# A change to a kernel

A Trainium2 kernel in Tile. Each change is traced through the code before it is run; then its result is given, and at the end why.

## The inputs

From the reference program:

~~~python
D_MODEL = 1024
BATCH = 1
SEQ = 512
DEPTH = 1
SSM_HEADS = 16
SSM_HEAD_DIM = 64
SSM_WIDTH = SSM_HEADS * SSM_HEAD_DIM
SSM_GROUPS = 2
SSM_STATE = 128
SSM_CONV = 4
SSM_CHUNK = 256
SSM_CONV_WIDTH = SSM_WIDTH + 2 * SSM_GROUPS * SSM_STATE
MLA_HEADS = 8
MLA_Q_RANK = 384
MLA_KV_RANK = 256
MLA_NOPE_DIM = 128
MLA_ROPE_DIM = 64
MLA_V_DIM = 128
MLA_WIDTH = MLA_HEADS * MLA_V_DIM
MIX_WIDTH = SSM_WIDTH + MLA_WIDTH
ATTN_BLOCK = 128
ROPE_THETA = 10000.0
IN_SPLITS = (SSM_WIDTH, SSM_CONV_WIDTH, SSM_HEADS, MLA_Q_RANK, MLA_KV_RANK, MLA_ROPE_DIM)
IN_WIDTH = sum(IN_SPLITS)
PEER_HEADS = 8
PEER_N_KEYS = 128
PEER_N_EXPERTS = PEER_N_KEYS ** 2
PEER_HALF_DIM = 128
PEER_TOPK = 16
PEER_TOKEN_BLOCK = 128
DEEPNORM_ALPHA = (2.0 * DEPTH) ** 0.25
DEEPNORM_BETA = (8.0 * DEPTH) ** -0.25
NORM_EPS = 1e-5
kernel_name = 'hybrid_ssd_mla_peer_block'
~~~

The reference program's inputs, by name, type and shape:

~~~text
x: float32 [1, 512, 1024]
ln_in_g: float32 [1024]
ln_in_b: float32 [1024]
w_in: float32 [1, 1024, 3280]
conv_w: float32 [1, 4, 1536]
conv_b: float32 [1, 1536]
dt_bias: float32 [1, 16]
a_log: float32 [1, 16]
d_skip: float32 [1, 16]
ssm_norm_g: float32 [1, 1024]
q_norm_g: float32 [1, 384]
w_q_b: float32 [1, 384, 1536]
kv_norm_g: float32 [1, 256]
w_kv_b: float32 [1, 256, 2048]
w_out: float32 [1, 2048, 1024]
ln_mix_g: float32 [1, 1024]
ln_mix_b: float32 [1, 1024]
w_query: float32 [1, 1024, 2048]
sub_keys: float32 [1, 8, 2, 128, 128]
u_table: float32 [1, 16384, 1024]
v_table: float32 [1, 16384, 1024]
ln_ffn_g: float32 [1, 1024]
ln_ffn_b: float32 [1, 1024]
~~~

## The kernel

This version passes the check below. Parts that the changes do not touch are left out, as marked.

~~~python
import math
from contextlib import ExitStack
import numpy as np
import concourse.bass as bass
import concourse.tile as tile
from concourse import mybir
from concourse._compat import with_exitstack
F32 = mybir.dt.float32
F32R = mybir.dt.float32r
F16 = mybir.dt.float16
BF16 = mybir.dt.bfloat16
I32 = mybir.dt.int32
U32 = mybir.dt.uint32
AF = mybir.ActivationFunctionType
OP = mybir.AluOpType
AX = mybir.AxisListType
PSUM = bass.MemoryType.PSUM
DRAM = bass.MemoryType.DRAM
S = 512
D = 1024
NB = 4
EPS = 1e-5
ALPHA = 2.0 ** 0.25
# ... lines 24 to 30 stand in the diff
C_SIN = C_COS + 512
C_END = C_SIN + 512
S_NT, S_NU, S_IO, S_IA, S_END = 0, 128, 256, 384, 640
P_CW, P_CB, P_LG, P_LB, P_QG, P_KG, P_SG, P_END = 0, 48, 60, 68, 76, 79, 81, 89
DBG = {}
@with_exitstack
def tile_block(ctx: ExitStack, tc: tile.TileContext, I, out):
    nc = tc.nc
    ctx.enter_context(tc.manual_schedule())
    V, A, T, G = nc.vector, nc.scalar, nc.tensor, nc.gpsimd
    opened = []
    def dump(name, ap):
        if name in DBG:
            nc.sync.dma_start(DBG[name], ap)
    def pool(name, bufs=1, **kw):
        p = tc.alloc_tile_pool(name=name, bufs=bufs, **kw)
        opened.append(p)
        return p
    def close(*ps):
        for p in ps:
            opened.remove(p)
            p.release()
    def mm3(ps, lh, ll, rh, rl, start, stop):
        T.matmul(ps, lh, rh, start=start, stop=False)
        T.matmul(ps, lh, rl, start=False, stop=False)
        T.matmul(ps, ll, rh, start=False, stop=stop)
    class Stream:
        def __init__(self, p, name, srcs, shape, raw=2, la=1, lo=None):
            self.lo = lo or (lambda n: V)
            self.p, self.name, self.srcs, self.shape, self.rawb, self.la = p, name, srcs, shape, raw, la
# ... lines 61 to 67 stand in the diff
        def splits(self, m):
            while self.ns < min(m, len(self.srcs)):
# ... lines 70 to 77 stand in the diff
                self.ns += 1
                self.loads(n + 1 + self.rawb)
        def get(self, n):
            self.w.pop(n - 1, None)
            self.splits(n + 1 + self.la)
            return self.w[n]
    def rsqrt(p, v, shape, tag):
        a = p.tile(shape, F32, name=tag + "a", bufs=2)
        b = p.tile(shape, F32, name=tag + "b", bufs=2)
        y = p.tile(shape, F32, name=tag + "y", bufs=2)
        V.tensor_scalar(a.bitcast(U32), v.bitcast(U32), 1, None, op0=OP.logical_shift_right)
        V.tensor_scalar(y.bitcast(U32), a.bitcast(U32), -1.0, float(0x5F3759DF), op0=OP.mult, op1=OP.add)
        for _ in range(3):
# ... lines 91 to 94 left out
    def norm_stats(p, t, tag):
        st = p.tile([128, 2, 6], F32, name=tag + "st", bufs=2)
        mv = p.tile([128, 2], F32, name=tag + "mv", bufs=2)
        ve = p.tile([128, 1], F32, name=tag + "ve", bufs=2)
# ... lines 99 to 105 left out
    C = cs2.tile([128, C_END], F32, name="C")
    PAR = cs2.tile([128, P_END], F32, name="PAR")
    HR = cs2.tile([128, 48], F32, name="HR")
    ident = cst.tile([128, 128], F32, name="ident")
    iotaE = cst.tile([128, 128, 8], F16, name="iotaE")
    iaE = cst.tile([128, 16, 16], F16, name="iaE")
    tri = C[:, C_TRI:C_TRI + 128]
    cosT = C[:, C_COS:C_COS + 512]
    sinT = C[:, C_SIN:C_SIN + 512]
    idb = cs2.tile([128, 128], BF16, name="idb")
    nt4 = cs2.tile([128, 4, 128], BF16, name="nt4")
    nub = cs2.tile([128, 128], BF16, name="nub")
    ones = cs2.tile([128, 128], F32, name="ones")
    def rows(t, i):
        nc.sync.dma_start(t, bass.AP(tensor=I["rows"].tensor, offset=I["rows"].offset + i * D,
                                       ap=[[0, 128], [D, 2], [1, D]]))
# ... lines 122 to 131 stand in the diff
    ssd = pool("ssd", side="right")
    ssw = pool("ssw", side="right")
    psA = pool("psA", bufs=4, space=PSUM)
    psB = pool("psB", bufs=4, space=PSUM)
    pa = lambda: psA.tile([128, 512], F32, name="pa")
# ... lines 137 to 154 stand in the diff
    ve4 = lnp.tile([128, NB], F32, name="ve4")
    for b in range(NB):
        st6 = lnp.tile([128, 2, 6], F32, name="st6", bufs=2)
        for i in range(2):
            V.bn_stats(st6[:, i], XH[:, b, i * 512:(i + 1) * 512])
        V.bn_aggr(mv4[:, b], st6.rearrange("p a b -> p (a b)"))
    V.tensor_scalar(ve4, mv4[:, :, 1], EPS, None, op0=OP.add)
    rs4 = rsqrt(lnp, ve4, [128, NB], "l0")
    nm4 = lnp.tile([128, NB], F32, name="nm4")
# ... lines 164 to 171 left out
        ps = pa() if k % 2 else pb()
# ... lines 173 to 175 left out
        A.activation(ht, ps, AF.Identity, bias=PAR[:, P_LB + k:P_LB + k + 1], scale=PAR[:, P_LG + k:P_LG + k + 1])
# ... lines 177 to 187 left out
    close(lnp)
    xs = ssd.tile([128, NB, D], F32, name="xs")
    btok = ssd.tile([128, NB, 2, 128], F32, name="btok")
    bcT = ssd.tile([128, 4, S], F32, name="bcT")
    kd = lat.tile([128, S], F32, name="kd")
    qlh = lat.tile([128, 3, S], F32R, name="qlh")
    qll = lat.tile([128, 3, S], F32R, name="qll")
    kvh = lat.tile([128, 2, S], F32R, name="kvh")
    kvl = lat.tile([128, 2, S], F32R, name="kvl")
# ... lines 197 to 203 stand in the diff
        for k in range(8):
            mm3(ps, h[:, k], l[:, k], HH[:, k], HL[:, k], k == 0, k == 7)
        return ps
    cu, co = {}, {}
    def conv_a(i, ps):
        c = i - 1
        u = wk.tile([128, S + 3], F32, name="cu", bufs=2)
        a = wk.tile([128, S], F32, name="ca", bufs=3)
# ... lines 212 to 223 left out
            o = wk.tile([128, S], F32, name="co", bufs=2)
        A.activation(o, a, AF.Silu)
        co[i] = o
    def conv_c(i):
# ... lines 228 to 230 left out
        ps = pb()
        for c in range(NB):
            T.transpose(ps[:, c * 128:(c + 1) * 128], o[:, c * 128:(c + 1) * 128], ident)
        pv = ps.rearrange("p (c t) -> p c t", c=NB)
# ... lines 235 to 246 left out
        ps = pb()
# ... lines 248 to 258 left out
        V.tensor_scalar(d, e, 2.0, None, op0=OP.add)
        V.reciprocal(r, d)
        V.tensor_tensor(e, e, r, op=OP.mult)
        V.tensor_tensor(d, e, e, op=OP.mult)
# ... lines 263 to 266 left out
        V.scalar_tensor_tensor(r, r, 2.0, e, op0=OP.mult, op1=OP.mult)
        V.scalar_tensor_tensor(dtt, x, 0.0, r, op0=OP.max, op1=OP.add)
        V.scalar_tensor_tensor(aa, dtt, -1.0, nA[:, None, :].to_broadcast([128, NB, 16]), op0=OP.mult, op1=OP.mult)
        yield
        af = aa.rearrange("p c h -> p (c h)")
        ps = pb()
# ... lines 273 to 278 left out
        A.activation(f(eac), f(nac), AF.Exp, scale=-1.0)
# ... lines 280 to 325 left out
    def ssd_y(c, g):
        y = xs[:, c]
        for q in (2 * g, 2 * g + 1):
            pd = pb()
            for h in range(4):
                hh = q * 4 + h
                T.matmul(pd[:, h * 128:(h + 1) * 128], SD["de"][:, hh],
                         SD["xdt"][:, (hh // 2) * 128:(hh // 2 + 1) * 128], start=True, stop=True)
            pv = bass.AP(tensor=pd.tensor, offset=pd.offset, ap=[pd.ap[0], [256, 2], [192, 2], [1, 64]])
            yv = y[:, q * 256:(q + 1) * 256].rearrange("p (a b q) -> p a b q", a=2, b=2)
            V.tensor_tensor(yv, yv, pv, op=OP.add)
    def ssd_s(c):
# ... lines 338 to 348 left out
    def gate(c):
        y = xs[:, c]
        V.tensor_tensor(y, y, zt[:, c], op=OP.mult)
        sc = ssw.tile([128, D], F32, name="xdw")
        A.activation(sc, y, AF.Square, accum_out=ssq[:, c:c + 1])
    def gate2(cs):
        n = len(cs)
        v = ssw.tile([128, n], F32, name=f"gv{n}", bufs=2)
        V.tensor_scalar(v, ssq[:, cs[0]:cs[0] + n], 1.0 / 1024, EPS, op0=OP.mult, op1=OP.add)
        rs = rsqrt(ssw, v, [128, n], f"rq{n}")
        for i, c in enumerate(cs):
            if i % 2:
# ... lines 361 to 366 stand in the diff
        if i == 0:
            A.activation(kd[0:80], ps[0:80], AF.Copy)
        else:
            conv_a(i, ps)
        if i >= 2:
# ... lines 372 to 379 stand in the diff
    conv_c(11)
    ssd_a(0, 1)
    work = {0: [(conv_c, 12), (ssd_x, 0)], 1: [(ssd_y, 0, 0), (ssd_y, 0, 1)],
# ... lines 383 to 391 stand in the diff
    for n in range(8):
# ... lines 393 to 460 stand in the diff
    ML = mix.tile([128, 16, S], F32R, name="ML")
    for k in range(8):
        ps = pa()
        for c in range(NB):
            T.transpose(ps[:, c * 128:(c + 1) * 128], xs[:, c, k * 128:(k + 1) * 128], ident)
        g = PAR[:, P_SG + k:P_SG + k + 1]
        A.activation(MH[:, k], ps, AF.Copy, scale=g)
        V.scalar_tensor_tensor(ML[:, k], ps, g, MH[:, k], op0=OP.mult, op1=OP.subtract)
    close(ssw)
# ... lines 470 to 620 stand in the diff
    close(lat)
    close(psP)
    close(psO)
# ... lines 624 to 651 stand in the diff
                cs = slice(e * 512, (e + 1) * 512)
                mm3(acc[b, e], MH[:, k, bs], ML[:, k, bs], h[:, cs], l[:, cs], k == 0, k == 15)
    def ln_mix(b, acc):
        t = lnq.tile([128, D], F32, name="xm", bufs=2)
        for e in range(2):
# ... lines 657 to 665 stand in the diff
        bs = slice(b * 128, (b + 1) * 128)
        for e in range(2):
            ps = px()
# ... lines 669 to 695 stand in the diff
                    scb[b] = px()
                T.matmul(scb[b][:, (m % 4) * 128:(m % 4 + 1) * 128], q[:, e * 128:(e + 1) * 128], SK[:, m],
# ... lines 698 to 705 stand in the diff
            for g in gs:
                V.max(val[:, g, 0:8], src(g))
# ... lines 708 to 714 stand in the diff
            for g in gs:
                V.max_index(idx[:, g, 8:16], val[:, g, 8:16], t2[g])
            yield len(gs) * 5 * (0.065 + w * 0.00105)
# ... lines 718 to 764 stand in the diff
        ps = pw()
        for e in range(3):
            T.transpose(ps[:, e * 128:(e + 1) * 128], ijg[:, e].rearrange("p h k -> p (h k)"), ident)
        ijT = gb.tile([128, 2, 128], F16, name="ijT", bufs=2)
        gT = gb.tile([128, 2, 128], F16, name="gT", bufs=2)
        A.activation(ijT.rearrange("p a b -> p (a b)"), ps[:, 0:256], AF.Copy)
        A.activation(gT[:, 0], ps[:, 256:384], AF.Copy, scale=GSC)
        V.scalar_tensor_tensor(gT[:, 1], ps[:, 256:384], GSC, gT[:, 0], op0=OP.mult, op1=OP.subtract)
        yield 0.4
        bc = [128, 128, 8]
        for g in range(16):
# ... lines 776 to 786 left out
            for hf in range(2):
# ... lines 788 to 792 left out
                q0 = (t0 + hf * 4) % 64
# ... lines 794 to 798 left out
        yield 0.1
    acc0, acc1 = {}, {}
    def pump(g, us):
        if g is None:
            return False
        while us > 0:
            c = next(g, None)
            if c is None:
# ... lines 807 to 865 stand in the diff
    close(psX)
    psV = pool("psV", space=PSUM)
    va = [[psV.tile([128, 512], F32, name=f"va{b}{e}") for e in range(2)] for b in range(3)]
    vst = pool("vst")
    vs = Stream(vst, "vs", [I["v"][i * 128:(i + 1) * 128, :] for i in range(128)], [128, 1024], raw=2)
    gt = {}
    def load_g(q):
        if q < 32 and q not in gt:
            gt[q] = vst.tile([128, NT // 64, 4, 64], F32, name="gt", bufs=2)
            nc.sync.dma_start(gt[q], gsp[:, :, q * 4:(q + 1) * 4, :].rearrange("b j i t -> j b i t"))
    PP = {}
    def v_prep(c):
# ... lines 878 to 881 left out
        P = vst.tile([128, NT], F32, name="P", bufs=2)
# ... lines 883 to 887 left out
        V.tensor_tensor(Pl, P, Ph, op=OP.subtract)
# ... lines 889 to 909 left out
        ijg = IJG.pop(3)
# ... lines 911 to 944 left out
        V.tensor_tensor(ac[0], ac[0], ac[1], op=OP.add)
        V.scalar_tensor_tensor(ac[0], x3, ALPHA, ac[0], op0=OP.mult, op1=OP.add)
# ... lines 947 to 949 left out
    fill = gather()
# ... lines 951 to 979 left out
        mv, rs = norm_stats(fin, t, "lf")
# ... lines 981 to 986 left out
def _host(inp):
# ... lines 988 to 993 left out
    wf = np.concatenate(cols, 1)
# ... lines 995 to 1008 left out
    c0 = np.zeros((128, S_END), f)
# ... lines 1010 to 1020 left out
    c[rot % 64, C_RK + r] = 1
    inv = (10000.0 ** (-np.arange(32) / 32.0)).astype(f)
    ang = (np.arange(S, dtype=f)[:, None] * inv).astype(np.float64)
    c[:, C_COS:C_COS + 512] = np.tile(np.cos(ang).T.astype(f), (4, 1))
    c[:, C_SIN:C_SIN + 512] = np.tile(np.concatenate([-np.sin(ang).T, np.sin(ang).T]).astype(f), (2, 1))
    o["cst"] = c
    wqb = a["w_q_b"][0].reshape(3, 128, 4, 2, 192)
    wkv = a["w_kv_b"][0].reshape(2, 128, 4, 2, 256)
    parts = []
# ... lines 1030 to 1041 stand in the diff
    o["u"] = u
    o["v"] = a["v_table"][0]
    return {k: np.ascontiguousarray(v, dtype=v.dtype) for k, v in o.items()}
def kernel(**inputs):
    import concourse.bacc as bacc
    from concourse.bass_utils import run_bass_kernel_spmd
    arrays = _host(inputs)
    nc = bacc.Bacc("TRN2", target_bir_lowering=False, num_devices=1)
    ins = {k: nc.dram_tensor(k, v.shape, mybir.dt.from_np(v.dtype), kind="ExternalInput").ap() for k, v in arrays.items()}
# ... lines 1051 to 1055 left out
~~~

## The check

Each version is built for the chip and then run in the instruction-level simulator with its race detector on. The run must end, and the outputs must be finite and agree with the reference within bounds. A version can fail by a data race, a semaphore race, a deadlock, NaN or inf, wrong values, a read of memory that it has not written, or a refusal by the build. The simulator fills memory that was never written with NaN and refuses most reads of bytes that still belong to an earlier tile. Tile gives a tile its slot at its first write; tiles of one tag take their slots in the order in which the code first writes them, while other ready work may be reordered; a deadlock over slots is found when the kernel is built.

## Change 1, to the kernel above

~~~diff
--- before.py
+++ after.py
@@ -24,7 +24,7 @@
 NEG = -1.0e30
 SCALE = 192.0 ** -0.5
 NT = 384
-LEAD = 31
+LEAD = 29
 GSC = 2.0 ** 14
 C_TRI, C_PQ, C_DK, C_RK = [i * 128 for i in range(4)]
 C_COS = 512
@@ -61,7 +61,7 @@
             self.raw, self.w, self.nl, self.ns = {}, {}, 0, 0
         def loads(self, m):
             while self.nl < min(m, len(self.srcs)):
-                t = self.p.tile(self.shape, F32, name=self.name + "r", bufs=self.rawb)
+                t = self.p.tile(self.shape, F32, name=self.name + "r", bufs=self.rawb)[:, :self.srcs[self.nl].shape[-1]]
                 nc.sync.dma_start(t, self.srcs[self.nl])
                 self.raw[self.nl] = t
                 self.nl += 1
@@ -70,8 +70,9 @@
                 n = self.ns
                 self.loads(n + 1)
                 r = self.raw.pop(n)
-                h = self.p.tile(self.shape, F32R, name=self.name + "h", bufs=self.la + 1)
-                l = self.p.tile(self.shape, F32R, name=self.name + "l", bufs=self.la + 1)
+                w = r.shape[-1]
+                h = self.p.tile(self.shape, F32R, name=self.name + "h", bufs=self.la + 1)[:, :w]
+                l = self.p.tile(self.shape, F32R, name=self.name + "l", bufs=self.la + 1)[:, :w]
                 A.activation(h, r, AF.Copy)
                 self.lo(n).tensor_tensor(l, r, h, op=OP.subtract)
                 self.w[n] = (h, l)
@@ -122,10 +123,10 @@
     dram = pool("dram", space=DRAM)
     xsp = dram.tile([NB, 128, D], F32, name="xsp")
     gsp = dram.tile([NT // 64, 128, 128, 64], F32, name="gsp")
+    wst = pool("wst")
     hp = pool("hp")
     HH = hp.tile([128, 8, S], F32R, name="HH")
     HL = hp.tile([128, 8, S], F32R, name="HL")
-    wst = pool("wst")
     xres = pool("xres")
     XH = xres.tile([128, NB, D], F32, name="XH")
     lat = pool("lat", side="right")
@@ -137,18 +138,39 @@
     pb = lambda: psB.tile([128, 512], F32, name="pb")
     zt = ssd.tile([128, NB, D], F32, name="zt")
     lnp = pool("lnp")
+    items, lo_eng = [], []
+    def plan(srcs, eng=None):
+        items.extend(srcs)
+        lo_eng.extend([eng or V] * len(srcs))
+    wo_ = [I["wo"][k] for k in range(16)]
+    wqn_ = [I["wqn"][k * 128:(k + 1) * 128, e * 1024:(e + 1) * 1024] for e in range(2) for k in range(8)]
+    ut_ = [I["ut"][i] for i in range(128)]
+    plan([I["wf"][i] for i in range(13)] + [I["wz"][i] for i in range(8)] + [I["wf"][i] for i in range(13, 18)])
+    plan([I["wqkv"][p][:, o:o + n] for p in range(4) for o, n in ((0, 896), (896, 640), (1536, 640))])
+    plan(wo_)
+    plan(wo_[:4])
+    plan(wqn_, G)
+    plan(wo_[4:], G)
+    plan(wo_)
+    plan([I["wqr"][m] for m in range(16)], G)
+    plan(ut_[:LEAD], G)
+    plan(wqn_, G)
+    plan(ut_[LEAD:])
+    win = Stream(wst, "wi", items, [128, 1024], raw=2, lo=lambda n: lo_eng[n])
+    cnt = [0]
+    def item():
+        cnt[0] += 1
+        return win.get(cnt[0] - 1)
     for b in range(NB):
         nc.sync.dma_start(XH[:, b], I["x"][b * 128:(b + 1) * 128, :])
-        if b == 0:
-            nc.sync.dma_start(ident, I["idn"])
-            nc.sync.dma_start(PAR, I["fpar"])
+    nc.sync.dma_start(ident, I["idn"])
+    nc.sync.dma_start(PAR, I["fpar"])
+    win.loads(1)
     nc.sync.dma_start(C, I["cst"])
     C0 = lnp.tile([128, S_END], F32, name="C0")
     nc.sync.dma_start(C0, I["cst0"])
     nc.sync.dma_start(HR, bass.AP(tensor=I["hrow"].tensor, offset=I["hrow"].offset, ap=[[0, 128], [1, 48]]))
     rows(zt[:, 0:2], 0)
-    win = Stream(wst, "wi", [I["wf"][i] for i in range(13)] + [I["wz"][i] for i in range(8)]
-                 + [I["wf"][i] for i in range(13, 18)], [128, 1024], raw=3)
     win.loads(2)
     V.memset(ones, 1.0)
     mv4 = lnp.tile([128, NB, 2], F32, name="mv4")
@@ -197,7 +219,7 @@
     kpe = [lat.tile([128, S], F32R, name=f"kpe{i}") for i in range(4)]
     wk = pool("wk")
     def proj(i):
-        h, l = win.get(i if i < 13 else i + 8)
+        h, l = item()
         h = h.rearrange("p (k c) -> p k c", k=8)
         l = l.rearrange("p (k c) -> p k c", k=8)
         ps = pa()
@@ -361,6 +383,25 @@
                 A.activation(xs[:, c], xs[:, c], AF.Copy, scale=rs[:, i:i + 1])
             else:
                 V.tensor_scalar(xs[:, c], xs[:, c], rs[:, i:i + 1], None, op0=OP.mult)
+    def rope(pool_, px, prot, tag):
+        a = pool_.tile([128, S], F32, name=tag, bufs=2)
+        b = pool_.tile([128, S], F32, name=tag, bufs=2)
+        V.tensor_tensor(a, px, cosT, op=OP.mult)
+        V.tensor_tensor(b, prot, sinT, op=OP.mult)
+        V.tensor_tensor(a, a, b, op=OP.add)
+        return a
+    def k_rope():
+        p1, p2 = pb(), pb()
+        T.matmul(p1, C[0:64, C_DK:C_DK + 128], kd[0:64], start=True, stop=True)
+        T.matmul(p2, C[0:64, C_RK:C_RK + 128], kd[0:64], start=True, stop=True)
+        kr = rope(wk, p1, p2, "co")
+        for e in range(2):
+            a, z = slice(e * 64, e * 64 + 64), slice(64 - e * 64, 128 - e * 64)
+            h, l = kpe[2 * e], kpe[2 * e + 1]
+            V.memset(h[z].bitcast(F32), 0.0)
+            V.memset(l[z].bitcast(F32), 0.0)
+            A.activation(h[a], kr[a], AF.Copy)
+            V.tensor_tensor(l[a], kr[a], h[a], op=OP.subtract)
     dp = dt_prep()
     for i in range(13):
         ps = proj(i)
@@ -372,8 +413,10 @@
             conv_b(i - 1)
         if i >= 3:
             conv_c(i - 2)
-        if i in (1, 2, 3):
+        if i in (2, 4, 9):
             next(dp)
+        if i == 3:
+            k_rope()
         if i == 12:
             ssd_a(0, 0)
     conv_b(12)
@@ -383,9 +426,9 @@
             2: [(ssd_s, 0), (ssd_a, 1, 0)], 3: [(ssd_a, 1, 1), (ssd_x, 1)],
             4: [(ssd_off, 1), (ssd_y, 1, 0), (ssd_y, 1, 1)], 5: [(ssd_s, 1), (ssd_a, 2, 0)],
             6: [(ssd_a, 2, 1), (ssd_x, 2)], 7: [(ssd_off, 2), (ssd_y, 2, 0), (ssd_y, 2, 1)],
-            8: [(ssd_s, 2), (ssd_a, 3, 0)], 9: [(ssd_a, 3, 1), (ssd_x, 3)],
-            10: [(gate, 0), (ssd_off, 3), (ssd_y, 3, 0), (ssd_y, 3, 1)],
-            11: [(gate, 1), (gate, 2), (gate, 3)], 12: [(gate2, (0, 1, 2, 3))]}
+            8: [(ssd_s, 2), (ssd_a, 3, 0), (gate, 0)], 9: [(ssd_a, 3, 1), (ssd_x, 3), (gate, 1)],
+            10: [(ssd_off, 3), (ssd_y, 3, 0), (ssd_y, 3, 1), (gate, 2)],
+            11: [(gate, 3)], 12: [(gate2, (0, 1, 2, 3))]}
     def do(n):
         for f, *a in work[n]:
             f(*a)
@@ -393,68 +436,57 @@
         hf, kp = divmod(n, 4)
         if kp == 0:
             acc = [pa() for _ in range(4)]
-        h, l = win.get(13 + n)
+        h, l = item()
         for kk in range(2):
             k = kp * 2 + kk
             wh, wl = h[:, kk * 512:(kk + 1) * 512], l[:, kk * 512:(kk + 1) * 512]
             for b in range(NB):
                 bs = slice(b * 128, (b + 1) * 128)
                 mm3(acc[b], HH[:, k, bs], HL[:, k, bs], wh, wl, k == 0, k == 7)
-        do(n)
         if kp == 3:
             for b in range(NB):
                 A.activation(zt[:, b, hf * 512:(hf + 1) * 512], acc[b], AF.Silu)
+        do(n)
     close(wk)
+    close(xres)
     wk2 = pool("wk2")
     qraw = {}
+    pss, sqs = {}, {}
+    def lat_sum(i):
+        if i in (13, 16):
+            pss[0] = pa()
+        T.matmul(pss[0], ones, sqs.pop(i), start=i in (13, 16), stop=i in (15, 17))
+    def lat_norm(i):
+        n = 384 if i == 15 else 256
+        r = wk2.tile([128, S], F32, name="rr")
+        ve = wk2.tile([128, S], F32, name="sq", bufs=3)
+        t2 = wk2.tile([128, S], F32, name="sq", bufs=3)
+        V.tensor_scalar(ve, pss[0], 1.0 / n, EPS, op0=OP.mult, op1=OP.add)
+        A.activation(r, ve, AF.Sqrt)
+        V.reciprocal(r, r)
+        V.scalar_tensor_tensor(t2, r, -0.5, r, op0=OP.mult, op1=OP.mult)
+        V.tensor_tensor(t2, t2, ve, op=OP.mult)
+        V.scalar_tensor_tensor(r, t2, 1.5, r, op0=OP.add, op1=OP.mult)
+        lo, hi, g0, oh, ol = (0, 3, P_QG, qlh, qll) if i == 15 else (3, 5, P_KG, kvh, kvl)
+        for m in range(lo, hi):
+            V.scalar_tensor_tensor(qraw[m], qraw[m], PAR[:, g0 + m - lo:g0 + m - lo + 1], r,
+                                   op0=OP.mult, op1=OP.mult)
+            A.activation(oh[:, m - lo], qraw[m], AF.Copy)
+            V.tensor_tensor(ol[:, m - lo], qraw[m], oh[:, m - lo], op=OP.subtract)
     for i in range(13, 18):
         ps = proj(i)
-        q = qraw[i - 13] = wk2.tile([128, S], F32, name=f"qr{(i - 13) % 3}")
+        q = qraw[i - 13] = wk2.tile([128, S], F32, name=f"qr{i - 13}")
         A.activation(q, ps, AF.Copy)
-        sq = wk2.tile([128, S], F32, name="sq", bufs=2)
-        A.activation(sq, ps, AF.Square)
+        sqs[i] = wk2.tile([128, S], F32, name="sq", bufs=3)
+        A.activation(sqs[i], ps, AF.Square)
+        if i > 13:
+            lat_sum(i - 1)
+        if i == 16:
+            lat_norm(15)
         do(i - 5)
-        if i in (13, 16):
-            pss = pa()
-        T.matmul(pss, ones, sq, start=i in (13, 16), stop=i in (15, 17))
-        if i in (15, 17):
-            n = 384 if i == 15 else 256
-            r = wk2.tile([128, S], F32, name="rr")
-            ve = wk2.tile([128, S], F32, name="sq", bufs=2)
-            t2 = wk2.tile([128, S], F32, name="sq", bufs=2)
-            V.tensor_scalar(ve, pss, 1.0 / n, EPS, op0=OP.mult, op1=OP.add)
-            A.activation(r, ve, AF.Sqrt)
-            V.reciprocal(r, r)
-            V.scalar_tensor_tensor(t2, r, -0.5, r, op0=OP.mult, op1=OP.mult)
-            V.tensor_tensor(t2, t2, ve, op=OP.mult)
-            V.scalar_tensor_tensor(r, t2, 1.5, r, op0=OP.add, op1=OP.mult)
-            lo, hi, g0, oh, ol = (0, 3, P_QG, qlh, qll) if i == 15 else (3, 5, P_KG, kvh, kvl)
-            for m in range(lo, hi):
-                V.scalar_tensor_tensor(qraw[m], qraw[m], PAR[:, g0 + m - lo:g0 + m - lo + 1], r,
-                                       op0=OP.mult, op1=OP.mult)
-                A.activation(oh[:, m - lo], qraw[m], AF.Copy)
-                V.tensor_tensor(ol[:, m - lo], qraw[m], oh[:, m - lo], op=OP.subtract)
-    def rope(pool_, px, prot):
-        a = pool_.tile([128, S], F32, name="sq", bufs=2)
-        b = pool_.tile([128, S], F32, name="sq", bufs=2)
-        V.tensor_tensor(a, px, cosT, op=OP.mult)
-        V.tensor_tensor(b, prot, sinT, op=OP.mult)
-        V.tensor_tensor(a, a, b, op=OP.add)
-        return a
-    p1, p2 = pa(), pa()
-    T.matmul(p1, C[0:64, C_DK:C_DK + 128], kd[0:64], start=True, stop=True)
-    T.matmul(p2, C[0:64, C_RK:C_RK + 128], kd[0:64], start=True, stop=True)
-    kr = rope(wk2, p1, p2)
-    for e in range(2):
-        a, z = slice(e * 64, e * 64 + 64), slice(64 - e * 64, 128 - e * 64)
-        h, l = kpe[2 * e], kpe[2 * e + 1]
-        V.memset(h[z].bitcast(F32), 0.0)
-        V.memset(l[z].bitcast(F32), 0.0)
-        A.activation(h[a], kr[a], AF.Copy)
-        V.tensor_tensor(l[a], kr[a], h[a], op=OP.subtract)
+    lat_sum(17)
+    lat_norm(17)
     close(wk2)
-    close(xres)
-    close(wst)
     close(hp)
     mix = pool("mix")
     MH = mix.tile([128, 16, S], F32R, name="MH")
@@ -470,151 +502,128 @@
     close(ssd)
     close(psB)
     close(psA)
-    psS = pool("psS", bufs=4, space=PSUM)
+    psS = pool("psS", bufs=3, space=PSUM)
     psT = pool("psT", bufs=2, space=PSUM)
     psO = pool("psO", bufs=1, space=PSUM)
-    psP = pool("psP", bufs=1, space=PSUM)
+    psP = pool("psP", bufs=2, space=PSUM)
     ml = pool("ml", side="right")
-    wq = Stream(ml, "wm", [I["wqkv"][p][:, o:o + n] for p in range(4) for o, n in ((0, 1152), (1152, 1024))],
-                [128, 1152], raw=2, la=1)
-    def wq_load(st, m):
-        while st.nl < min(m, 8):
-            n = st.nl
-            w = 1152 if n % 2 == 0 else 1024
-            t = ml.tile([128, 1152], F32, name="wmr", bufs=2)
-            nc.sync.dma_start(t[:, :w], st.srcs[n])
-            if w < 1152:
-                pass
-            st.raw[n] = t
-            st.nl += 1
-    def wq_split(st, m):
-        while st.ns < min(m, 8):
-            n = st.ns
-            wq_load(st, n + 1)
-            w = 1152 if n % 2 == 0 else 1024
-            r = st.raw.pop(n)
-            h = ml.tile([128, 1152], F32R, name="wmh", bufs=2)
-            l = ml.tile([128, 1152], F32R, name="wml", bufs=2)
-            A.activation(h[:, :w], r[:, :w], AF.Copy)
-            V.tensor_tensor(l[:, :w], r[:, :w], h[:, :w], op=OP.subtract)
-            st.w[n] = (h, l)
-            st.ns += 1
-            wq_load(st, n + 3)
-    qh = ml.tile([128, 3, S], F32R, name="qh")
-    ql = ml.tile([128, 3, S], F32R, name="ql")
-    kh = ml.tile([128, 2, S], F32R, name="kh")
-    kl = ml.tile([128, 2, S], F32R, name="kl")
+    pp = lambda: psP.tile([128, 512], F32, name="pp")
     pt3 = [[ml.tile([128, 256], F32R, name=f"pt3{i}{j}") for j in range(2)] for i in range(2)]
     for i in range(2):
         for j in range(2):
             V.memset(pt3[i][j][:, 0:128].bitcast(F32), 0.0)
-    vv = {}
+    vv, QN, KN, QP, PT, MO = {}, {}, {}, {}, {}, {}
     def evac(ps, h, l):
         A.activation(h, ps, AF.Copy)
         V.tensor_tensor(l, ps, h, op=OP.subtract)
-    def mla_proj(p):
-        wq_split(wq, 2 * p + 1)
-        wh, wl = wq.w.pop(2 * p)
-        wh, wl = (x.rearrange("p (t k c) -> p t k c", t=3, k=3) for x in (wh, wl))
-        for t in range(3):
-            ps = psP.tile([128, 512], F32, name="pp")
+    def pair(nm, w=S, bufs=2):
+        return (ml.tile([128, w], F32R, name=nm + "h", bufs=bufs), ml.tile([128, w], F32R, name=nm + "l", bufs=bufs))
+    def mla_proj(h):
+        p = h // 2
+        if h % 2 == 0:
+            wh, wl = item()
+            ps = pp()
             for k in range(3):
-                mm3(ps, wh[:, t, k], wl[:, t, k], qlh[:, k], qll[:, k], k == 0, k == 2)
-            if t < 2:
-                evac(ps, qh[:, t], ql[:, t])
-            else:
-                qx = ml.tile([128, S], F32, name="qx")
-                A.activation(qx, ps, AF.Copy)
+                ks = slice(k * 128, k * 128 + 128)
+                mm3(ps, wh[:, ks], wl[:, ks], qlh[:, k], qll[:, k], k == 0, k == 2)
+            qx = ml.tile([128, S], F32, name="qx")
+            A.activation(qx, ps, AF.Copy)
+            yield
+            wh, wl = wh[:, 384:], wl[:, 384:]
+            vh = ml.tile([128, NB, 256], F32R, name="vh", bufs=2)
+            vl = ml.tile([128, NB, 256], F32R, name="vl", bufs=2)
+            for b2 in range(2):
+                ps = pp()
+                for e in range(2):
+                    b = b2 * 2 + e
+                    bs = slice(b * 128, (b + 1) * 128)
+                    for k in range(2):
+                        ks = slice(k * 256, k * 256 + 256)
+                        mm3(ps[:, e * 256:(e + 1) * 256], kvh[:, k, bs], kvl[:, k, bs], wh[:, ks], wl[:, ks],
+                            k == 0, k == 1)
+                evac(ps, vh[:, b2 * 2:b2 * 2 + 2].rearrange("p a b -> p (a b)"),
+                     vl[:, b2 * 2:b2 * 2 + 2].rearrange("p a b -> p (a b)"))
+                if b2 == 0:
+                    pr = pp()
+                    T.matmul(pr, C[:, C_PQ:C_PQ + 128], qx, start=True, stop=True)
+                    a = rope(ml, qx, pr, "rp")
+                    QP[p] = pair("qp")
+                    evac(a, *QP[p])
                 yield
-                pr = psP.tile([128, 512], F32, name="pp")
-                T.matmul(pr, C[:, C_PQ:C_PQ + 128], qx, start=True, stop=True)
-                a = rope(ml, qx, pr)
-                A.activation(qh[:, 2], a, AF.Copy)
-                V.tensor_tensor(ql[:, 2], a, qh[:, 2], op=OP.subtract)
-            if t == 0:
-                wq_split(wq, 2 * p + 2)
-            yield
-        wh, wl = wq.w.pop(2 * p + 1)
-        kw = [x[:, 0:512].rearrange("p (h k c) -> p h k c", h=2, k=2) for x in (wh, wl)]
-        vw = [x[:, 512:1024].rearrange("p (k c) -> p k c", k=2) for x in (wh, wl)]
-        for t in range(2):
-            ps = psP.tile([128, 512], F32, name="pp")
-            for k in range(2):
-                mm3(ps, kw[0][:, t, k], kw[1][:, t, k], kvh[:, k], kvl[:, k], k == 0, k == 1)
-            evac(ps, kh[:, t], kl[:, t])
-            yield
-        vh = ml.tile([128, NB, 256], F32R, name="vh", bufs=2)
-        vl = ml.tile([128, NB, 256], F32R, name="vl", bufs=2)
-        for b2 in range(2):
-            ps = psP.tile([128, 512], F32, name="pp")
-            for e in range(2):
-                b = b2 * 2 + e
-                bs = slice(b * 128, (b + 1) * 128)
-                for k in range(2):
-                    mm3(ps[:, e * 256:(e + 1) * 256], kvh[:, k, bs], kvl[:, k, bs], vw[0][:, k], vw[1][:, k],
-                        k == 0, k == 1)
-            evac(ps, vh[:, b2 * 2:b2 * 2 + 2].rearrange("p a b -> p (a b)"),
-                 vl[:, b2 * 2:b2 * 2 + 2].rearrange("p a b -> p (a b)"))
-            yield
-        vv[p] = (vh, vl)
-        wq_split(wq, 2 * p + 3)
-    PT = {}
-    def scores(h):
+            vv[p] = (vh, vl)
+        wh, wl = item()
+        ps = pp()
+        for k in range(3):
+            ks = slice(k * 128, k * 128 + 128)
+            mm3(ps, wh[:, ks], wl[:, ks], qlh[:, k], qll[:, k], k == 0, k == 2)
+        QN[h] = pair("qn")
+        evac(ps, *QN[h])
+        yield
+        ps = pp()
+        for k in range(2):
+            ks = slice(384 + k * 128, 512 + k * 128)
+            mm3(ps, wh[:, ks], wl[:, ks], kvh[:, k], kvl[:, k], k == 0, k == 1)
+        KN[h] = pair("kn")
+        evac(ps, *KN[h])
+        yield
+    def scores(h, qb):
         e = h % 2
-        for qb in range(NB):
-            n = max(256, 128 * (qb + 1))
-            qs = slice(qb * 128, (qb + 1) * 128)
-            ps = psS.tile([128, 512], F32, name="psc")
-            mm3(ps[:, :n], qh[:, e, qs], ql[:, e, qs], kh[:, e, :n], kl[:, e, :n], True, False)
-            mm3(ps[:, :n], qh[:, 2, qs], ql[:, 2, qs], kpe[2 * e][:, :n], kpe[2 * e + 1][:, :n], False, False)
-            T.matmul(ps[:, qs], idb, nub, start=False, stop=True)
-            n = 128 * (qb + 1)
-            mx = ml.tile([128, 1], F32, name="mx", bufs=4)
-            sm = ml.tile([128, 1], F32, name="sm", bufs=4)
-            V.tensor_reduce(mx, ps[:, :n], axis=AX.X, op=OP.max)
-            V.tensor_scalar(mx, mx, -SCALE, None, op0=OP.mult)
-            P = ml.tile([128, S], F32, name="P", bufs=8)
-            A.activation(P[:, :n], ps[:, :n], AF.Exp, bias=mx, scale=SCALE, accum_out=sm)
-            V.reciprocal(sm, sm)
-            V.tensor_scalar(P[:, :n], P[:, :n], sm, None, op0=OP.mult)
-            PT[h, qb] = P
-    def pv(h):
+        n = max(256, 128 * (qb + 1))
+        qs = slice(qb * 128, (qb + 1) * 128)
+        ps = psS.tile([128, 512], F32, name="psc")
+        q, k, qp = QN[h], KN[h], QP[h // 2]
+        mm3(ps[:, :n], q[0][:, qs], q[1][:, qs], k[0][:, :n], k[1][:, :n], True, False)
+        mm3(ps[:, :n], qp[0][:, qs], qp[1][:, qs], kpe[2 * e][:, :n], kpe[2 * e + 1][:, :n], False, False)
+        T.matmul(ps[:, qs], idb, nub, start=False, stop=True)
+        n = 128 * (qb + 1)
+        mx = ml.tile([128, 1], F32, name="mx", bufs=4)
+        sm = ml.tile([128, 1], F32, name="sm", bufs=4)
+        V.tensor_reduce(mx, ps[:, :n], axis=AX.X, op=OP.max)
+        V.tensor_scalar(mx, mx, -SCALE, None, op0=OP.mult)
+        P = ml.tile([128, S], F32, name="P", bufs=8)
+        A.activation(P[:, :n], ps[:, :n], AF.Exp, bias=mx, scale=SCALE, accum_out=sm)
+        V.reciprocal(sm, sm)
+        V.tensor_scalar(P[:, :n], P[:, :n], sm, None, op0=OP.mult)
+        PT[h, qb] = P
+    TT = {}
+    def p_tr(h, kb):
+        ps = psT.tile([128, 512], F32, name="pt")
+        q0 = kb * 128
+        for qb in range(kb, NB):
+            T.transpose(ps[:, qb * 128:(qb + 1) * 128], PT[h, qb][:, q0:q0 + 128], ident)
+        if kb < 3:
+            th, tl = pair("th")
+            evac(ps[:, q0:], th[:, q0:], tl[:, q0:])
+            TT[h, kb] = (th[:, q0:], tl[:, q0:], q0)
+        else:
+            th, tl = pt3[h % 2]
+            evac(ps[:, 384:], th[:, 128:], tl[:, 128:])
+            TT[h, kb] = (th, tl, 256)
+    def p_v(h, kb):
         vh, vl = vv[h // 2]
         hs = slice((h % 2) * 128, (h % 2) * 128 + 128)
-        po = psO.tile([128, 512], F32, name="po")
-        pend = None
-        for kb in (0, 1, 2, 3, 4):
-            if kb < 4:
-                ps = psT.tile([128, 512], F32, name="pt")
-                q0 = kb * 128
-                for qb in range(kb, NB):
-                    T.transpose(ps[:, qb * 128:(qb + 1) * 128], PT[h, qb][:, q0:q0 + 128], ident)
-                if kb < 3:
-                    th = ml.tile([128, S], F32R, name="th", bufs=2)
-                    tl = ml.tile([128, S], F32R, name="tl", bufs=2)
-                    evac(ps[:, q0:], th[:, q0:], tl[:, q0:])
-                    cur = (kb, th[:, q0:], tl[:, q0:], q0)
-                else:
-                    th, tl = pt3[h % 2]
-                    evac(ps[:, 384:], th[:, 128:], tl[:, 128:])
-                    cur = (kb, th, tl, 256)
-            if pend is not None:
-                k, th, tl, q0 = pend
-                mm3(po[:, q0:], vh[:, k, hs], vl[:, k, hs], th, tl, k == 0, k == 3)
-            pend = cur
-        for qb in range(NB):
-            PT.pop((h, qb))
-        evac(po, MH[:, 8 + h], ML[:, 8 + h])
+        if kb == 0:
+            MO[h] = psO.tile([128, 512], F32, name="po")
+        th, tl, q0 = TT.pop((h, kb))
+        mm3(MO[h][:, q0:], vh[:, kb, hs], vl[:, kb, hs], th, tl, kb == 0, kb == 3)
+        if kb == 3:
+            evac(MO.pop(h), MH[:, 8 + h], ML[:, 8 + h])
     for _ in mla_proj(0):
         pass
-    for h in range(8):
-        scores(h)
-        if h % 2 and h < 7:
-            for _ in mla_proj(h // 2 + 1):
-                pass
+    for h in range(9):
+        g = mla_proj(h + 1) if h < 7 else iter(())
+        for q in range(4):
+            if h < 8:
+                scores(h, q)
+            if h:
+                if q:
+                    p_v(h - 1, q - 1)
+                p_tr(h - 1, q)
+            next(g, None)
+        for _ in g:
+            pass
         if h:
-            pv(h - 1)
-    pv(7)
+            p_v(h - 1, 3)
     dump("MH", MH.bitcast(F32))
     dump("ML", ML.bitcast(F32))
     close(ml)
@@ -624,28 +633,27 @@
     close(psT)
     close(psS)
     close(cs2)
-    psU = pool("psU", bufs=2, space=PSUM)
     psX = pool("psX", bufs=2, space=PSUM)
     psW = pool("psW", bufs=4, space=PSUM)
+    psU = pool("psU", bufs=2, space=PSUM, side="right")
     px = lambda: psX.tile([128, 512], F32, name="px")
     pw = lambda: psW.tile([128, 512], F32, name="pw")
+    pu = lambda: psU.tile([128, 512], F32, name="pu")
     xt = pool("xt", side="right")
-    XTH = xt.tile([128, 8, S], F32R, name="XTH")
-    XTL = xt.tile([128, 8, S], F32R, name="XTL")
-    ust = pool("ust", side="right")
+    XTH = xt.tile([128, 8, NT], F32R, name="XTH")
+    XTL = xt.tile([128, 8, NT], F32R, name="XTL")
     rt = pool("rt", side="right")
+    X3H = rt.tile([128, 8, 128], F32R, name="X3H")
+    X3L = rt.tile([128, 8, 128], F32R, name="X3L")
     lnq = pool("lnq")
     ROW = lnq.tile([128, 2, D], F32, name="ROW")
     rows(ROW, 2)
-    wo, wqs = [I["wo"][k] for k in range(16)], [I["wqr"][k] for k in range(16)]
-    st = Stream(ust, "us", wo + wqs + wo + wqs + [I["ut"][i] for i in range(128)], [128, 1024], raw=2,
-                lo=lambda n: G if n >= 32 else V)
     hres = {}
     def load_h(b):
         hres[b] = lnq.tile([128, D], F32, name="hres", bufs=2)
         nc.sync.dma_start(hres[b], xsp[b])
-    def w_out_step(n0, acc, bl, k):
-        h, l = st.get(n0 + k)
+    def w_out_step(acc, bl, k):
+        h, l = item()
         for b in bl:
             bs = slice(b * 128, (b + 1) * 128)
             for e in range(2):
@@ -657,9 +665,8 @@
             cs = slice(e * 512, (e + 1) * 512)
             V.scalar_tensor_tensor(t[:, cs], hres[b][:, cs], ALPHA, acc[b, e], op0=OP.mult, op1=OP.add)
         mv, rs = norm_stats(lnq, t, "lm")
-        V.tensor_scalar(t, t, mv[:, 0:1], rs, op0=OP.subtract, op1=OP.mult)
-        V.tensor_tensor(t, t, ROW[:, 0], op=OP.mult)
-        V.tensor_tensor(t, t, ROW[:, 1], op=OP.add)
+        V.scalar_tensor_tensor(t, t, mv[:, 0:1], ROW[:, 0], op0=OP.subtract, op1=OP.mult)
+        V.scalar_tensor_tensor(t, t, rs, ROW[:, 1], op0=OP.mult, op1=OP.add)
         nc.sync.dma_start(xsp[b], t)
         return t
     def xt_block(b, t):
@@ -669,27 +676,28 @@
             for k in range(4):
                 T.transpose(ps[:, k * 128:(k + 1) * 128], t[:, (e * 4 + k) * 128:(e * 4 + k + 1) * 128], ident)
             pv_ = ps.rearrange("p (k c) -> p k c", k=4)
-            A.activation(XTH[:, e * 4:e * 4 + 4, bs], pv_, AF.Copy)
-            V.tensor_tensor(XTL[:, e * 4:e * 4 + 4, bs], pv_, XTH[:, e * 4:e * 4 + 4, bs], op=OP.subtract)
+            oh, ol = (X3H[:, e * 4:e * 4 + 4], X3L[:, e * 4:e * 4 + 4]) if b == 3 else \
+                (XTH[:, e * 4:e * 4 + 4, bs], XTL[:, e * 4:e * 4 + 4, bs])
+            A.activation(oh, pv_, AF.Copy)
+            V.tensor_tensor(ol, pv_, oh, op=OP.subtract)
     SK = rt.tile([128, 16, 128], F32, name="SK")
     nc.sync.dma_start(SK.rearrange("p a b -> p (a b)"), I["skT"])
     sc, scb, qT = {}, {}, {}
-    def w_query_step(n0, p, m):
+    def w_query_fm(m):
         if m < 16:
-            h, l = st.get(n0 + m)
+            h, l = item()
             h = h.rearrange("p (k c) -> p k c", k=8)
             l = l.rearrange("p (k c) -> p k c", k=8)
             ps = pw()
-            ts = slice(p * 256, (p + 1) * 256)
             for k in range(8):
-                mm3(ps[:, :256], h[:, k], l[:, k], XTH[:, k, ts], XTL[:, k, ts], k == 0, k == 7)
+                mm3(ps[:, :256], h[:, k], l[:, k], XTH[:, k, 128:384], XTL[:, k, 128:384], k == 0, k == 7)
             qT[m] = rt.tile([128, 256], F32, name="qT", bufs=2)
             A.activation(qT[m], ps[:, :256], AF.Copy)
         if m > 0:
             m -= 1
             q = qT.pop(m)
             for e in range(2):
-                b = 2 * p + e
+                b = 1 + e
                 if m == 0:
                     sc[b] = rt.tile([128, 16, 128], F32, name="sc", bufs=2)
                 if m % 4 == 0:
@@ -698,8 +706,46 @@
                          start=True, stop=True)
                 if m % 4 == 3:
                     A.activation(sc[b][:, m - 3:m + 1].rearrange("p a b -> p (a b)"), scb[b], AF.Copy)
+    def w_query_tm(b, pool_q):
+        xh = (lambda k: (X3H[:, k], X3L[:, k])) if b == 3 else \
+            (lambda k: (XTH[:, k, b * 128:(b + 1) * 128], XTL[:, k, b * 128:(b + 1) * 128]))
+        sc[b] = rt.tile([128, 16, 128], F32, name="sc", bufs=2)
+        pend = []
+        def finish(hf, q):
+            for e in range(2):
+                ps = px()
+                for k in range(4):
+                    T.transpose(ps[:, k * 128:(k + 1) * 128], q[:, (e * 4 + k) * 128:(e * 4 + k + 1) * 128], ident)
+                qt = rt.tile([128, 512], F32, name="qt", bufs=2)
+                A.activation(qt, ps, AF.Copy)
+                yield 0
+                ps = px()
+                m0 = hf * 8 + e * 4
+                for k in range(4):
+                    T.matmul(ps[:, k * 128:(k + 1) * 128], qt[:, k * 128:(k + 1) * 128], SK[:, m0 + k],
+                             start=True, stop=True)
+                A.activation(sc[b][:, m0:m0 + 4].rearrange("p a b -> p (a b)"), ps, AF.Copy)
+                yield 0
+        tail = iter(())
+        for hf in range(2):
+            acc = [pool_q(), pool_q()]
+            for k in range(8):
+                h, l = item()
+                xh_, xl_ = xh(k)
+                for e in range(2):
+                    cs = slice(e * 512, (e + 1) * 512)
+                    mm3(acc[e], xh_, xl_, h[:, cs], l[:, cs], k == 0, k == 7)
+                if k % 2:
+                    next(tail, None)
+                yield 1.3
+            q = rt.tile([128, D], F32, name="eq")
+            for e in range(2):
+                A.activation(q[:, e * 512:(e + 1) * 512], acc[e], AF.Copy)
+            tail = finish(hf, q)
+        for _ in tail:
+            yield 0.3
     TV, TI, TS, PO = {}, {}, {}, {}
-    def top16(src, w, val, idx, n, tag, rep):
+    def top16(src, w, val, idx, n):
         for g0 in range(0, n, 4):
             gs = range(g0, min(n, g0 + 4))
             t2 = {}
@@ -708,7 +754,7 @@
             for g in gs:
                 V.max_index(idx[:, g, 0:8], val[:, g, 0:8], src(g))
             for g in gs:
-                t2[g] = rt.tile([128, 256], F32, name="t2", bufs=4)[:, :w]
+                t2[g] = rt.tile([128, 128], F32, name="t2", bufs=4)[:, :w]
                 V.match_replace(t2[g], val[:, g, 0:8], src(g), NEG)
             for g in gs:
                 V.max(val[:, g, 8:16], t2[g])
@@ -718,47 +764,59 @@
     def stage1(b):
         TV[b] = rt.tile([128, 16, 16], F32, name="tv", bufs=3)
         TI[b] = rt.tile([128, 16, 16], U32, name="ti", bufs=3)
-        yield from top16(lambda g: sc[b][:, g], 128, TV[b], TI[b], 16, "t2", 1)
+        yield from top16(lambda g: sc[b][:, g], 128, TV[b], TI[b], 16)
         sc.pop(b)
     IJG = {}
     def stage2(b):
         tv = TV[b].rearrange("p (h e) a -> p h e a", e=2)
-        cand = rt.tile([128, 8, 16, 16], F32, name="cand")
-        for h in range(2):
-            hs = slice(h * 4, h * 4 + 4)
-            for hh in range(h * 4, h * 4 + 4):
-                V.tensor_tensor(cand[:, hh], tv[:, hh, 0, :, None].to_broadcast([128, 16, 16]),
-                                tv[:, hh, 1, None, :].to_broadcast([128, 16, 16]), op=OP.add)
-        yield 2.6
+        cand = rt.tile([128, 8, 88], F32, name="cand")
+        for c0, a0, na, w in ((0, 0, 1, 16), (16, 1, 3, 8), (40, 4, 12, 4)):
+            sh = [128, 8, na, w]
+            V.tensor_tensor(cand[:, :, c0:c0 + na * w].rearrange("p h (a b) -> p h a b", a=na),
+                            tv[:, :, 0, a0:a0 + na, None].to_broadcast(sh),
+                            tv[:, :, 1, None, 0:w].to_broadcast(sh), op=OP.add)
+        yield 1.0
         ts = rt.tile([128, 8, 16], F32, name="ts", bufs=2)
         po = rt.tile([128, 8, 16], U32, name="po", bufs=2)
-        yield from top16(lambda g: cand[:, g].rearrange("p a b -> p (a b)"), 256, ts, po, 8, "c2", 1)
-        ab = rt.tile([128, 2, 8, 16], U32, name="ab")
-        abf = rt.tile([128, 2, 8, 16], F16, name="abf")
-        V.tensor_scalar(ab[:, 0], po, 4, None, op0=OP.logical_shift_right)
-        V.tensor_scalar(ab[:, 1], po, 15, None, op0=OP.bitwise_and)
-        V.tensor_copy(abf, ab)
-        ti = rt.tile([128, 8, 2, 16], F16, name="tif")
-        V.tensor_copy(ti.rearrange("p h e a -> p (h e) a"), TI[b])
+        yield from top16(lambda g: cand[:, g], 88, ts, po, 8)
+        sm_ = lambda n, dt=F32: rt.tile([128, 128], dt, name=n)
+        p3, p2, pf, a1, af, b1 = sm_("p3", U32), sm_("p2", U32), sm_("pf"), sm_("a1"), sm_("af"), sm_("b1")
+        abf = rt.tile([128, 2, 128], F16, name="abf")
+        pos = po.rearrange("p h k -> p (h k)")
+        V.tensor_scalar(p3, pos, 3, None, op0=OP.logical_shift_right)
+        V.tensor_scalar(p2, pos, 2, None, op0=OP.logical_shift_right)
+        V.tensor_copy(pf, pos)
+        V.tensor_scalar(a1, p3, -1.0, 0.0, op0=OP.add, op1=OP.max)
+        V.scalar_tensor_tensor(af, p2, -6.0, a1, op0=OP.add, op1=OP.max)
+        V.tensor_scalar(a1, af, 8.0, 8.0, op0=OP.mult, op1=OP.add)
+        V.tensor_scalar(b1, af, 4.0, 24.0, op0=OP.mult, op1=OP.add)
+        V.tensor_copy(abf[:, 0], af)
+        V.tensor_tensor(a1, a1, b1, op=OP.min)
+        V.tensor_scalar(b1, af, 0.0, 8.0, op0=OP.is_equal, op1=OP.mult)
+        V.tensor_tensor(pf, pf, a1, op=OP.subtract)
+        V.tensor_tensor(abf[:, 1], pf, b1, op=OP.add)
+        ti = rt.tile([128, 2, 8, 16], F16, name="tif")
+        V.tensor_copy(ti.rearrange("p e h a -> p h e a"), TI[b].rearrange("p (h e) a -> p h e a", e=2))
+        yield 1.8
         ijg = rt.tile([128, 3, 8, 16], F32, name="ijg", bufs=2)
-        for e in range(2):
-            eq = rt.tile([128, 8, 16, 16], F16, name="eq")
-            V.tensor_tensor(eq, abf[:, e, :, None, :].to_broadcast([128, 8, 16, 16]),
-                            iaE[:, None].to_broadcast([128, 8, 16, 16]), op=OP.is_equal)
-            V.tensor_tensor(eq, eq, ti[:, :, e, :, None].to_broadcast([128, 8, 16, 16]), op=OP.mult)
-            V.tensor_reduce(ijg[:, e], eq.rearrange("p h a k -> p h k a"), axis=AX.X, op=OP.add)
-            yield 5.5
+        eq = rt.tile([128, 16, 16, 16], F16, name="eq")
+        sh = [128, 16, 16, 16]
+        abv = abf.rearrange("p e (h k) -> p (e h) k", k=16)
+        V.tensor_tensor(eq, abv[:, :, None, :].to_broadcast(sh), iaE[:, None].to_broadcast(sh), op=OP.is_equal)
+        V.tensor_tensor(eq, eq, ti.rearrange("p e h a -> p (e h) a")[:, :, :, None].to_broadcast(sh), op=OP.mult)
+        yield 6.6
+        for w in (8, 4, 2):
+            V.tensor_tensor(eq[:, :, :w], eq[:, :, :w], eq[:, :, w:2 * w], op=OP.add)
+        V.tensor_tensor(ijg[:, 0:2].rearrange("p e h k -> p (e h) k"), eq[:, :, 0], eq[:, :, 1], op=OP.add)
         d = rt.tile([128, 8, 16], F32, name="dd")
         sm = rt.tile([128, 8], F32, name="smm")
         V.tensor_tensor(d, ts, ts[:, :, 0:1].to_broadcast([128, 8, 16]), op=OP.subtract)
         A.activation(d, d, AF.Exp)
-        yield 0.5
+        yield 2.7
         V.tensor_reduce(sm, d, axis=AX.X, op=OP.add)
         V.reciprocal(sm, sm)
         V.tensor_tensor(ijg[:, 2], d, sm[:, :, None].to_broadcast([128, 8, 16]), op=OP.mult)
         IJG[b] = ijg
-        if f"ijg{b}" in DBG:
-            dump(f"ijg{b}", ijg)
         yield 0.6
     def build_g(b):
         ijg = IJG.pop(b)
@@ -807,59 +865,70 @@
                 return False
             us -= c
         return True
-    load_h(0)
-    load_h(1)
-    acc = {(b, e): pw() for b in (0, 1) for e in range(2)}
-    for k in range(16):
-        w_out_step(0, acc, (0, 1), k)
-    xm = [ln_mix(b, acc) for b in (0, 1)]
-    for b in (0, 1):
-        xt_block(b, xm[b])
-    dump("x1", xsp)
-    for m in range(17):
-        w_query_step(16, 0, m)
-    load_h(2)
-    load_h(3)
     def chain(*gs):
         for g in gs:
             yield from g
-    fill = chain(stage1(0), stage1(1))
-    acc = {(b, e): pw() for b in (2, 3) for e in range(2)}
+    load_h(0)
+    load_h(1)
+    acc = {(0, e): pu() for e in range(2)}
     for k in range(16):
-        w_out_step(32, acc, (2, 3), k)
+        w_out_step(acc, (0,), k)
+    x0 = ln_mix(0, acc)
+    load_h(2)
+    acc = {(b, e): pw() for b in (1, 2) for e in range(2)}
+    for k in range(4):
+        w_out_step(acc, (1, 2), k)
+    xt_block(0, x0)
+    for _ in w_query_tm(0, pu):
+        pass
+    fill = stage1(0)
+    for k in range(4, 16):
+        w_out_step(acc, (1, 2), k)
         pump(fill, 1.6)
-    xm = [ln_mix(b, acc) for b in (2, 3)]
-    for b in (2, 3):
-        xt_block(b, xm[b - 2])
     pump(fill, 1e9)
+    x1 = ln_mix(1, acc)
+    load_h(3)
+    x2 = ln_mix(2, acc)
+    fill = stage2(0)
+    acc = {(3, e): pu() for e in range(2)}
+    for k in range(16):
+        w_out_step(acc, (3,), k)
+        if k == 6:
+            xt_block(1, x1)
+        if k == 10:
+            xt_block(2, x2)
+    x3_ = ln_mix(3, acc)
+    for m in range(4):
+        w_query_fm(m)
+        pump(fill, 2.0)
+    xt_block(3, x3_)
     close(lnq)
     close(mix)
     ap_ = pool("act")
     gb = pool("gb")
-    fill = chain(stage2(0), build_g(0), stage2(1), build_g(1))
-    for m in range(17):
-        w_query_step(48, 1, m)
+    fill = chain(fill, build_g(0))
+    for m in range(4, 17):
+        w_query_fm(m)
         pump(fill, 2.6)
     ACT = {}
     def u_chunk(c):
-        h, l = st.get(64 + c)
+        h, l = item()
         h = h.rearrange("p (k j) -> p k j", k=8)
         l = l.rearrange("p (k j) -> p k j", k=8)
-        ps = psU.tile([128, NT], F32, name="pu")
+        ps = pu()[:, :NT]
         for k in range(8):
-            mm3(ps, h[:, k], l[:, k], XTH[:, k, :NT], XTL[:, k, :NT], k == 0, k == 7)
+            mm3(ps, h[:, k], l[:, k], XTH[:, k], XTL[:, k], k == 0, k == 7)
         ACT[c] = ap_.tile([128, NT], F32, name="act", bufs=LEAD)
         A.activation(ACT[c], ps, AF.Gelu)
-    fill = chain(fill, stage1(2), stage2(2), build_g(2))
-    uc = 0
-    while uc < LEAD:
+    fill = chain(fill, stage1(1), stage1(2), stage2(1), build_g(1), stage2(2), build_g(2))
+    more = True
+    for uc in range(LEAD):
         more = pump(fill, 3.9)
         u_chunk(uc)
-        uc += 1
-        if not more:
-            break
-    pump(fill, 1e9)
-    for q in range(0):
+    uc = LEAD
+    while more:
+        more = pump(fill, 5.0)
+    for _ in w_query_tm(3, pu):
         pass
     close(gb)
     close(psW)
@@ -1030,12 +1099,14 @@
     for p in range(4):
         q = wqb[:, :, p]
         t = np.stack([q[:, :, 0, :128], q[:, :, 1, :128], q[:, :, :, 128:].reshape(3, 128, 128)])
-        kk = wkv[:, :, p, :, :128].transpose(1, 2, 0, 3).reshape(128, 512)
+        t = t.transpose(2, 0, 1, 3).reshape(128, 3, 384)
+        kk = wkv[:, :, p, :, :128].transpose(1, 2, 0, 3).reshape(128, 2, 256)
         vvv = wkv[:, :, p, :, 128:].reshape(2, 128, 256).transpose(1, 0, 2).reshape(128, 512)
-        parts.append(np.concatenate([t.transpose(2, 0, 1, 3).reshape(128, 1152), kk, vvv], 1))
+        parts.append(np.concatenate([t[:, 2], vvv, t[:, 0], kk[:, 0], t[:, 1], kk[:, 1]], 1))
     o["wqkv"] = np.stack(parts)
     o["wo"] = a["w_out"][0].reshape(16, 128, 1024)
     o["wqr"] = a["w_query"][0].reshape(8, 128, 16, 128).transpose(2, 1, 0, 3).reshape(16, 128, 1024)
+    o["wqn"] = a["w_query"][0]
     o["skT"] = a["sub_keys"][0].reshape(16, 128, 128).transpose(2, 0, 1).reshape(128, 2048)
     u = a["u_table"][0]
     o["ut"] = u.reshape(128, 128, 8, 128).transpose(0, 3, 2, 1).reshape(128, 128, 1024)
~~~

### Trace

1. Hunks in order.
- `LEAD` 31 to 29: sets `act` bufs.
- `Stream`: raw, h and l tiles are cut to the source width.
- `wst` opens below `hp`; one `win` stream with a `plan` list replaces three streams, consumed through `item()`.
- `rope`/`k_rope` move into the conv loop (tags `co`, `pb`); `dp` steps move to i = 2, 4, 9.
- Gate work moves earlier; `xres` closes before `wk2`; latent sums become `lat_sum`/`lat_norm` (`sq` bufs 3, `qr0..4`).
- MLA is rewritten per head: psS 3, psT 2, psO 1, psP 2; `pair` tiles.
- Router: `psU` on the right side, `XTH` 384 wide plus `X3H`/`X3L`; `w_query_fm` for blocks 1 and 2, `w_query_tm` for blocks 0 and 3; an 88-wide `cand`; a new driver order.
- Host: `wqkv` column order, new `wqn`.

2. Does the item order match? Projections take 13 wf, 8 wz, 5 wf = 26. MLA takes (896, 640, 640) per pair: `mla_proj(0)` takes two, `mla_proj(1)` one, 12 in all. Then wo 16, wo 4, wqn 16, wo 12, wo 16, wqr 16, ut 29, wqn 16, ut 99. The driver calls block 0 (16), k 0..3, `w_query_tm(0)`, k 4..15, block 3 (16), fm 0..15 (m = 16 takes none), 29 `u_chunk`, `w_query_tm(3)`. All agree. The split for n+1 reuses the slot of n-1, whose readers are already issued.

3. Host columns: 384 + 512 = 896, then 384 + 256 twice, total 2176. Slices `384 + k * 128` and `wh[:, 384:]` with `k * 256` match `[t2, vvv, t0, kk0, t1, kk1]`. `wqn` is [1024, 2048], cut e outer and k inner, as `hf` and `k` consume it. Closed.

4. `k_rope` at i = 3: `co[2]` was just written by `conv_b(2)` and is read by `conv_c(2)` at i = 4. Tag `co` has two slots, which `a` and `b` take. Does that cycle? `b` is first written on VectorE; `conv_c(2)` needs TensorE transposes. Before them TensorE runs `proj(4)`, whose weights were split at `get(3)`, ahead of `k_rope`. Its `pa` slot came free when `kd` was copied. Nothing printed there waits on VectorE past `b`, so there is no cycle. The middle of `dt_prep` is left out and is not judged.

5. `sq` bufs 3: order sq13, sq14, sq15, sq16, ve, t2, sq17. If sq17 takes sq16's slot, it waits on `lat_sum(16)`, a TensorE matmul that needs only sq16 and a `pa` bank. No cycle. Between the first `pss` write and its last matmul stand two projections and do(9), do(10), the same number as before.

6. Space, MLA phase, bytes per partition. Left: cst 3072, wst 6 × 4096 = 24576, mix 65536, sum 93184. Right: cs2 about 8740, lat 30720. ml: pairs 4 × 2 × 2 × 2048 = 32768, rp 4096, vh/vl 16384, P 16384, pt3 4096, qx 2048, statistics 256 with padding, sum 76032. Total 208676 of about 212800; it fits. In the act phase rt grows 11008, xt falls 8192, act falls 3072: net −256. While ssd and ssw live, left is 93184, below the earlier hp + wst + xres + wk of about 95256. PSUM: 3+2+1+2 = 8 and 2+4+2 = 8 banks.

7. MLA rings: P bufs 8 holds two heads; `th` bufs 2 with `p_v(q-1)` issued before `p_tr(q)`; `vh` of pair p reuses p−2, last read one loop earlier. `po` is evacuated before the next head's kb 0. Each matmul group has its own bank. Closed.

8. `stage2` decode: positions are b for a = 0; 8a+8+b for a 1..3; 4a+24+b for a ≥ 4. At pos 39, p3−1 = 3 and p2−6 = 3, so a = 3 and b = 39−32 = 7. At pos 44, a = 5, offset min(48, 44) = 44, b = 0. At pos 5, a = 0, 5−8+8 = 5. Pairs with (a+1)(b+1) ≤ 16 are all kept. The F16 halving tree adds one nonzero value of at most 127, which is exact. Tag `eq` is shared by `q` and the mask, and their uses do not overlap: four `next(tail)` calls finish hf 0 before hf 1 writes `q`.

9. `psX` has two slots under tag `px`. Who holds them around `xt_block(3, x3_)`? The driver is
`for m in range(4): w_query_fm(m)` … `xt_block(3, x3_)`.
Inside, scores lag by one: `if m > 0: m -= 1`. Trip m = 0 only makes `qT[0]`. Trip m = 1 handles 0: `if m % 4 == 0:` gives `scb[b] = px()` for b = 1 and b = 2, taking both slots. Trips 2 and 3 handle 1 and 2. The evacuation `if m % 4 == 3: A.activation(sc[b]..., scb[b], AF.Copy)` has not been reached; it belongs to `w_query_fm(4)`.

10. `xt_block` then does `ps = px()` and `T.transpose(ps[...])`. This first write needs the release of `scb[1]` or `scb[2]`. Each still has an access to come: the matmul for m = 3 and the ScalarE copy, both in `w_query_fm(4)` after `close(mix)`. Could another engine free the slot? No: the missing accesses begin with a TensorE matmul that follows the transposes in TensorE's own instruction order. Per the Trainium skill's TensorE page, the engine only pulls LDWEIGHTS ahead; MATMULs keep program order, and a transpose is a MATMUL in transpose mode. So transpose waits for slot, slot waits for copy, copy waits for a matmul behind the transpose.

11. Can the build move that matmul forward? It is independent of `xt_block(3)`, so a reordering scheduler could place it first. The kernel, however, enters `tc.manual_schedule()`, whose name points to code order being kept; its effect is not printed. If order is kept, the cycle is certain on every run.

12. Other `px` users: `xt_block(0)`, `w_query_tm(0)`, `xt_block(1)` and `xt_block(2)` run before any `fm`; `w_query_tm(3)` runs after fm 16, with both `scb` copied. `hres` and `xm` rings of 2 have their old readers issued before reuse. `sc[3]` comes after `stage1(1)`. These close.

13. Weighing: layout, decode, item order and space hold. The fault met first is in step 10: both `px` slots are held by half-filled `scb` tiles when `xt_block(3, x3_)` asks for another on the same engine. The forecast is a deadlock over PSUM slots, found at build, the remaining doubt being whether the scheduler may move the matmul past the blocked transposes.

Verdict before the run: it deadlocks (chance of passing: 25 in 100).

### Result

The version deadlocked.

~~~text
DeadlockException: Deadlock detected!
Tile px_4682 (needed by I-4683, InstMatmult from kernel.py::677) is waiting for a slot of tag 'px' (without tag= or offset=, a tile's tag is its name) of pool 'psX' (bufs=2); all of that tag's slots are held by px_4550, px_4553.
Tile wir_4708 (needed by I-4709, InstDMACopy from kernel.py::65) is waiting for a slot of tag 'wir' (without tag= or offset=, a tile's tag is its name) of pool 'wst' (bufs=2); all of that tag's slots are held by wir_4583, wir_4643.
If the tiles on a line above must be live at the same time, raise bufs= for their tag or give some of them another tag.
  line 1123, in kernel: with tile.TileContext(nc) as tc:
~~~

## Trying a fix

Steps 9 and 10 found this fault: `px_4682` is the `xt_block(3, x3_)` tile, and `px_4550` and `px_4553` are the two `scb` tiles. The `wir_4708` line is likely downstream. The repair lets `w_query_fm(4)` finish and copy both first, keeping query work after `ln_mix(3)`.

~~~diff
--- before.py
+++ after.py
@@ -899,5 +899,5 @@
             xt_block(2, x2)
     x3_ = ln_mix(3, acc)
-    for m in range(4):
+    for m in range(5):
         w_query_fm(m)
         pump(fill, 2.0)
@@ -908,5 +908,5 @@
     gb = pool("gb")
     fill = chain(fill, build_g(0))
-    for m in range(4, 17):
+    for m in range(5, 17):
         w_query_fm(m)
         pump(fill, 2.6)
~~~

After trip 4 both `scb` tiles have all their matmuls and copies ahead of `xt_block(3, x3_)`, and the next pair starts only at trip 5. The item order, the trips and the space are unchanged. One more `pump` of 2.0 runs before the pools change, but `stage2(0)` yields about 19 in all, so it only advances. The remaining risk is a fault later in the driver or in left-out lines that the deadlock hid. Chance of passing: 85 in 100.

The patched version passed the check.

The run confirms that trip 4 frees both slots and that no further fault stood behind the stop; the patched version was not run on a chip. The patch cures the fault. It gives up having trip 4's query work written after `xt_block(3, x3_)`; placing that call before the loop would be another cure, untested. The forecast's "so it only advances" is false: `pump` overshoots, and the fifth call runs `stage2(0)` to its end, which is harmless.

## Why change 1 failed

The rule is that a tag's slot comes free only after the last access to its tile. If that access is, or as here the ScalarE copy waits for, a matmul written behind the transpose that wants the slot, on the same engine, and that engine keeps code order, as here under `tc.manual_schedule()`, neither can go first. The message bears on this. Before the change all 17 `w_query_step` trips ran unbroken, so both `scb` were copied before the next `xt_block`.

On a chip. The build stops while the instructions are being ordered, so no program exists and nothing reaches a chip.

The trace in hindsight. The forecast was right, by the true cause; steps 9 and 10 decided it.

Step 7 says "Each matmul group has its own bank", which is false: the `vh` loop puts two groups in one `pp` tile (`e * 256`). They are safe because their columns are disjoint and the first group ends before the second starts. Step 6 says "hp + wst + xres + wk of about 95256": the printed tiles of those four pools give 32768 + 28672 + 16384 + 14360 = 92184, and 95256 includes the 3072 of `cst`. Parts of `wk` are left out.

The result answers step 11: the build did not move the matmul forward. Step 11 rested on the unprinted effect of `manual_schedule`. The patched version keeps `k_rope`, so step 4 hides no deadlock.

To carry over. When a software-pipelined loop is cut in two and other work is put between the parts, list the tiles the lagging stage still holds at the cut and compare them with the `bufs` of every tag that the inserted work asks for. With each engine kept in code order, as under `tc.manual_schedule()`, it deadlocks where every slot of the tag still needs an access that comes, directly or through another engine, behind the work that waits for the slot.
